# A change to a kernel

A Trainium2 kernel in Tile. Each change is traced through the code before it is run; then its result is given, and at the end why.

## The inputs

From the reference program:

~~~python
D_MODEL = 1024
BATCH = 1
SEQ = 512
DEPTH = 2
GRID_W = 64
CTX_LEN = 256
HEAD_DIM = 64
GROUP_W = D_MODEL // 4
N_HEADS = GROUP_W // HEAD_DIM
N_KV_HEADS = N_HEADS // 2
GQ = N_HEADS // N_KV_HEADS
KV_W = N_KV_HEADS * HEAD_DIM
IN_W = 5 * GROUP_W + 2 * (GROUP_W + 2 * KV_W)
SHORT_CONV = 3
CONF_CONV = 31
WINDOW = 128
Q_BLOCK = 128
N_EXPERTS = 16
EXPERT_FF = D_MODEL
CAPACITY_FACTOR = 2
ROPE_THETA = 10000.0
EPS = 1e-6
DEPTH_2 = 1
ROPE_THETA_2 = 500000.0
D_FF = 2816
MLA_HEADS = 8
MLA_Q_RANK = 256
MLA_KV_RANK = 128
MLA_NOPE = 64
MLA_ROPE = 32
MLA_V = 64
MLA_WIDTH = MLA_HEADS * MLA_V
DIFF_HEADS = 4
DIFF_HEAD_DIM = 64
DIFF_ROT = DIFF_HEAD_DIM // 4
DIFF_WIDTH = DIFF_HEADS * 2 * DIFF_HEAD_DIM
IN_SPLITS = (MLA_Q_RANK, MLA_KV_RANK, MLA_ROPE, DIFF_WIDTH, DIFF_WIDTH, DIFF_WIDTH, D_MODEL, D_MODEL)
IN_COLS = sum(IN_SPLITS)
_first_inputs = second_inputs
_narrow_inputs = second_inputs
_drawn_inputs = setup_inputs
def setup_inputs(seed=0):
    out = dict(first_inputs(seed))
    for name, value in second_inputs(seed + 1).items():
        if name != "x":
            out[name + "_2"] = value
    return out
def setup_inputs(seed=0):
    import zlib
    import numpy as np
    out = dict(_drawn_inputs(seed))
    spreads = {}
    factors = {'sink': 8.0,
     'q_norm_g': 8.0,
     'k_norm_g': 8.0,
     'diff_lam_q2_2': 7.208,
     'diff_lam_k2_2': 7.208}
    for name, (base, spread) in spreads.items():
        noise = np.random.default_rng([zlib.crc32(name.encode()), seed]).standard_normal(out[name].shape)
        drawn = base * np.exp(spread * noise) if base else spread * noise
        out[name] = __import__('jax').numpy.asarray(drawn.astype(out[name].dtype))
    for name, factor in factors.items():
        out[name] = (out[name] * factor).astype(out[name].dtype)
    return out
~~~

## The kernel

This version passes the check below. Parts that the changes do not touch are left out, as marked.

~~~python
from contextlib import ExitStack
import concourse.bass as bass
import concourse.tile as tile
from concourse import mybir
F32 = mybir.dt.float32
F32R = mybir.dt.float32r
BF = mybir.dt.bfloat16
I32 = mybir.dt.int32
U32 = mybir.dt.uint32
AF = mybir.ActivationFunctionType
ALU = mybir.AluOpType
AX = mybir.AxisListType
PSUM = bass.MemoryType.PSUM
DRAM = bass.MemoryType.DRAM
D = 1024
S = 512
C = 256
# ... lines 18 to 25 stand in the diff
PI_PARTS = (6.28125, 0.0019350051879882812, 3.0199159819e-07)
PV = {}
_n = 0
for _name, _w in (
    ("n1", 16), ("n2", 16), ("c", 16), ("adab", 96), ("cwa", 12), ("cwb", 124), ("cbb", 4),
    ("lng", 4), ("lnb", 4), ("router", 256), ("f1n", 8), ("mixn", 8), ("f2n", 8), ("mqn", 2),
    ("mkn", 1), ("subln", 1),
):
    PV[_name] = (_n, _w)
    _n += _w
NPV = _n
CT = {}
_n = 0
for _name, _w in (
    ("ident", 128), ("mgt", 128), ("mlt", 128), ("cos", 256), ("sin", 256), ("iota", 512),
    ("half", 1), ("quar", 1), ("invf", 24),
):
    CT[_name] = (_n, _w)
    _n += _w
NCT = _n
RV = {}
_n = 0
for _name, _w in (("qkg", 256), ("sink", 8)):
    RV[_name] = (_n, _w)
    _n += _w
NRV = _n
def MARK(_):
    pass
class Kern:
    def __init__(self, tc, ctx, a):
        self.tc, self.nc, self.a = tc, tc.nc, a
        nc = self.nc
        self.const = ctx.enter_context(tc.tile_pool(name="const", bufs=1))
        self.xy = ctx.enter_context(tc.tile_pool(name="xy", bufs=2))
        self.wp = ctx.enter_context(tc.tile_pool(name="wp", bufs=NW))
# ... lines 61 to 71 left out
        self.cap = 2
# ... lines 73 to 77 left out
    def phase(self, **pools):
        es = ExitStack()
        for name, bufs in pools.items():
            setattr(self, name, es.enter_context(self.tc.tile_pool(name=self.nm(name), bufs=bufs)))
        return es
    def w8(self, shape, dt=F32, s="w", pool=None):
        return (pool or self.wp).tile([128] + list(shape), dt, name=self.nm(s), tag="w")
    def one(self, pool, shape, dt=F32, s="o", bufs=None):
        return pool.tile([128] + list(shape), dt, name=self.nm(s), tag=s, bufs=bufs)
    def t2(self, shape=(512,), dt=F32, s="t"):
        return self.t2p.tile([128] + list(shape), dt, name=self.nm(s), tag="t2")
    def p3(self, shape=(768,), dt=F32, s="p"):
        return self.p3p.tile([128] + list(shape), dt, name=self.nm(s), tag="p3")
    def sm(self, w, tag, dt=F32, bufs=None):
        return self.smp.tile([128, w], dt, name=self.nm(tag), tag=tag, bufs=bufs)
    def pa(self, shape=(512,)):
        return self.psa.tile([128] + list(shape), F32, name=self.nm("pa"), tag="pa")
    def pb(self, shape=(1024,)):
        return self.psb.tile([128] + list(shape), F32, name=self.nm("pb"), tag="pb")
    def load_consts(self):
        nc, a, const = self.nc, self.a, self.const
        self.pv = const.tile([128, NPV], F32, name="pv")
# ... lines 100 to 104 left out
        self.ident = self.ctv("ident")
        self.identb = const.tile([128, 128], BF, name="identb")
        nc.vector.tensor_copy(self.identb, self.ident)
        self.mgt = const.tile([128, 128], BF, name="mgtb")
        nc.vector.tensor_copy(self.mgt, self.ctv("mgt"))
        self.mlt = const.tile([128, 128], BF, name="mltb")
        nc.vector.tensor_copy(self.mlt, self.ctv("mlt"))
        self.junk = const.tile([128, 1024], BF, name="junk")
    def pvv(self, name, i0=0, n=None):
        o, w = PV[name]
        n = w - i0 if n is None else n
        return self.pv[:, o + i0:o + i0 + n]
    def ctv(self, name):
        o, w = CT[name]
        return self.ct[:, o:o + w]
# ... lines 120 to 123 left out
    def issue(self):
        shape, ap, kind = self.entries[self.nissued]
        pool = self.wp
        if kind == "x" and self.wx is not None and (self.nissued - self.w0) % (NW + NW2) >= NW:
            pool = self.wx
        t = self.w8(shape, pool=pool)
        self.nc.sync.dma_start(out=t, in_=ap)
        self.ring.append(t)
        self.nissued += 1
    def pump(self):
        while self.nissued < len(self.entries) and self.nissued - self.nfree < self.cap:
            if self.cap > NW and self.entries[self.nissued][2] != "x":
                break
            self.issue()
    def take(self):
        if not self.ring:
            self.issue()
        self.ntaken += 1
        return self.ring.pop(0)
# ... lines 143 to 154 stand in the diff
        return hi, lo
    def rsqrt(self, v, w):
        nc = self.nc
        y = self.sm(w, f"rsy{w}")
        t = self.sm(w, f"rst{w}")
        nc.vector.tensor_scalar(t.bitcast(I32), v.bitcast(I32), 1, None, op0=ALU.logical_shift_right)
        nc.vector.tensor_scalar(y.bitcast(I32), t.bitcast(I32), -1.0, float(0x5F3759DF),
                                op0=ALU.mult, op1=ALU.add)
        for _ in range(3):
            nc.vector.scalar_tensor_tensor(t, y, -0.5, v, op0=ALU.mult, op1=ALU.mult)
            nc.vector.tensor_tensor(t, t, y, op=ALU.mult)
            nc.vector.scalar_tensor_tensor(y, t, 1.5, y, op0=ALU.add, op1=ALU.mult)
        return y
    def rms_scale(self, src, nt):
        nc = self.nc
        ss = self.sm(nt, f"ss{nt}")
        for t in range(nt):
            nc.scalar.activation(out=self.junk, in_=src(t), func=AF.Square, accum_out=ss[:, t:t + 1])
        v = self.sm(nt, f"v{nt}")
        nc.vector.tensor_scalar(v, ss, 1.0 / D, EPS, op0=ALU.mult, op1=ALU.add)
        return self.rsqrt(v, nt)
    def split(self, src, hi, lo, eng=None):
        nc = self.nc
        nc.scalar.copy(hi, src)
        (eng or nc.gpsimd).tensor_tensor(lo, src, hi.bitcast(F32), op=ALU.subtract)
    def evac(self, out, in_):
        self.evn += 1
        if self.evn % 2:
            self.nc.scalar.copy(out, in_)
        else:
            self.nc.vector.tensor_copy(out, in_)
    def mm3(self, ps, l, r, first, last):
        nc = self.nc
        nc.tensor.matmul(ps, lhsT=l[0], rhs=r[0], start=first, stop=False)
        nc.tensor.matmul(ps, lhsT=l[0], rhs=r[1], start=False, stop=False)
        nc.tensor.matmul(ps, lhsT=l[1], rhs=r[0], start=False, stop=last)
# ... lines 191 to 203 left out
    def mods_round(self, l, r):
        MARK("mods_round")
        nc = self.nc
        ps = self.pa()
        for k in range(8):
            w = self.take()
            for g in range(4):
                nc.tensor.matmul(ps[32 * g:32 * g + 32, :], lhsT=self.sT[:, k, :], rhs=w[:, g * 512:(g + 1) * 512],
                                 start=(k == 0), stop=(k == 7))
            self.rel(1)
        md = self.t2()
        nc.scalar.copy(md, ps)
        pt = self.pa((4, 4, 32))
        for j in range(4):
            nc.tensor.transpose(pt[:, j].rearrange("p g m -> p (g m)"), md[:, j * 128:(j + 1) * 128], self.ident)
        for m in range(2):
            nc.vector.tensor_tensor(
                self.mods[l][:, m, r * 16:(r + 1) * 16].rearrange("p (g j) -> p g j", g=4),
                pt[:, :, :, m].rearrange("p j g -> p g j"),
                self.pvv("adab", l * 48 + r * 16, 16).rearrange("p (g j) -> p g j", g=4),
                op=ALU.add)
    def mod(self, l, m, i):
        return self.mods[l][:, m, i * 8:(i + 1) * 8]
    def affine(self, l, m, which):
        a = self.const.tile([128, 8], F32, name=self.nm("aff"))
        self.nc.vector.scalar_tensor_tensor(a, self.mod(l, m, 3 * which + 1), 1.0,
                                            self.pvv("n2" if which else "n1", l * 8, 8),
                                            op0=ALU.add, op1=ALU.mult)
        return a
    def row_bcast(self, vec, out, halves=None):
        nc = self.nc
        for h in range(2):
            ps = self.pa()
            for j in range(4):
                k = 4 * h + j
                nc.tensor.matmul(ps[:, j * 128:(j + 1) * 128], lhsT=vec[:, k:k + 1].to_broadcast([128, 128]),
                                 rhs=self.ident, start=True, stop=True)
            self.evac(out[:, h * 512:(h + 1) * 512], ps)
    def dense_entries(self, name, l, n0, n1, shape):
        for i in range(n0, n1):
            src = self.a[name][l, i] if l is not None else self.a[name][i]
            if len(shape) == 2:
                src = src.rearrange("p (a b) -> p a b", a=shape[0])
            self.entries.append((list(shape), src, "d"))
    def ada_entries(self, l, r):
        for k in range(8):
            self.entries.append(([2048], self.a["ada_w"][l * D + k * 128:l * D + (k + 1) * 128, r * 2048:(r + 1) * 2048], "a"))
    def expert_entries(self, l):
        for e in range(16):
            for nm in ("w_gate", "w_up", "w_down"):
                for q in range(4):
                    r0 = (l * 16 + e) * D + q * 256
                    self.entries.append(([2, 1024], self.a[nm][r0:r0 + 256, :].rearrange("(k p) f -> p k f", p=128), "x"))
# ... lines 257 to 264 stand in the diff
                self.ada_entries(1, 0)
            self.dense_entries("w_out", l, 0, 4, (4, 512))
            self.expert_entries(l)
        self.block2_entries()
    def block2_entries(self):
        def ffn(i):
            for f0, nf in ((0, 6), (6, 5)):
                for p in range(f0, f0 + nf):
                    self.dense_entries(f"f{i}g", None, p, p + 1, (8, 256))
                    self.dense_entries(f"f{i}u", None, p, p + 1, (8, 256))
                for h in range(2):
                    for q in range(3):
                        n = 4 if f0 == 0 or q < 2 else 2
                        r = (2 * f0 + 4 * q) * 128
                        self.entries.append(([n, 512], self.a[f"f{i}d"][r:r + n * 128, h * 512:(h + 1) * 512]
                                             .rearrange("(k p) f -> p k f", p=128), "d"))
        ffn(1)
        self.dense_entries("z0", None, 0, 2, (4, 416))
        self.dense_entries("wuq", None, 0, 1, (2, 768))
        self.dense_entries("wukv", None, 0, 1, (1, 1024))
        self.dense_entries("zd", None, 0, 6, (4, 512))
        for j in range(8):
            self.dense_entries("zg", None, j, j + 1, (8, 256))
            if j % 2 == 0:
                self.dense_entries("proj", None, j // 2, j // 2 + 1, (16, 128))
        self.dense_entries("wout2", None, 0, 4, (4, 512))
        ffn(2)
    def load_x(self, src, srcc):
        nc = self.nc
        if src is not None:
            self.x = [self.xy.tile([128, 2, 1024], F32, name=self.nm("x"), tag="xy") for _ in range(2)]
            for t in range(4):
                nc.scalar.dma_start(out=self.xt(t), in_=src[t * 128:(t + 1) * 128, :])
# ... lines 298 to 305 left out
    def first_block(self):
# ... lines 307 to 310 left out
        nc.scalar.activation(out=self.sT[:, :, 0:2], in_=self.pvv("c").rearrange("p (k m) -> p k m", m=2), func=AF.Silu)
        self.mods = [self.const.tile([128, 2, 48], F32, name=f"mods{l}") for l in range(2)]
        self.pump()
        self.rope_angles()
        es = self.phase(t2p=4)
        self.mods_round(0, 0)
        es.close()
        for l in range(2):
            self.layer(l)
    def layer(self, l):
# ... lines 321 to 327 stand in the diff
        hT = []
        for m, nt, src in T:
            A = self.affine(l, m, 0)
            B = self.mod(l, m, 0)
            r = self.rms_scale(src, nt)
            for t in range(nt):
                nc.vector.tensor_scalar(src(t), src(t), r[:, t:t + 1], None, op0=ALU.mult)
            n = nt * 128
            hi = self.one(self.hp, (8, n), F32R, f"hh{m}")
            lo = self.one(self.hp, (8, n), F32R, f"hl{m}")
            sel = lambda t: (lambda k: t[:, k])
            self.norm_T(src, nt, lambda k: A[:, k:k + 1], lambda k: B[:, k:k + 1], sel(hi), sel(lo))
            hT.append((sel(hi), sel(lo)))
        yT = [self.xy.tile([128, 4, 512], F32, name=self.nm("y"), tag="xy") for _ in range(2)]
        y = [lambda k: yT[k // 4][:, k % 4]]
# ... lines 343 to 363 stand in the diff
        self.moe(l, T)
    def conv_group(self, l, hT, y, last):
        MARK("conv_group")
        nc = self.nc
# ... lines 368 to 441 stand in the diff
            for t in range(nt):
                nc.vector.tensor_scalar(zs[t], zs[t], mv3[:, t, 0:1], r[:, t:t + 1], op0=ALU.subtract, op1=ALU.mult)
            for ch in range(2):
                pp = self.pa()
                for t in range(nt):
                    nc.tensor.transpose(pp[:, t * 128:(t + 1) * 128], zs[t][:, ch * 128:(ch + 1) * 128], self.ident)
                nc.scalar.activation(out=y[m](2 + ch), in_=pp[:, :n], func=AF.Silu,
                                     scale=self.pvv("lng", l * 2 + ch, 1), bias=self.pvv("lnb", l * 2 + ch, 1))
    def qkv_group(self, l, hT, last):
# ... lines 451 to 453 left out
        qcT = self.one(self.att, (2, 2, 256), s="qcT") if not last else None
        kT = [self.one(self.att, (2, 768), s=f"kT{i}") for i in range(2)]
        V = self.one(self.att, (6, 2, 128), s="V")
        W = [self.take_hl() for _ in range(2)]
        order = [(0, t) for t in range(NX)] + [(1, t) for t in range(NC)]
        cosb = self.ctv("cos").rearrange("p (t d) -> p t d", t=4)
        sinb = self.ctv("sin").rearrange("p (t a b i) -> p t a b i", t=4, a=2, b=2)
        for kind in range(2):
            if kind == 1:
                W = [self.take_hl() for _ in range(2)]
            for m, t in order:
                c0 = 256 if (m == 1 and last) else 0
                pp = self.pa()
                for k in range(8):
                    self.mm3(pp[:, c0:512], [h(k)[:, t * 128:(t + 1) * 128] for h in hT[m]],
                             [w[:, k % 4, c0:512] for w in W[k // 4]], k == 0, k == 7)
                kt = t + 4 * m
                nc.scalar.copy(V[:, kt, kind, :], pp[:, 384:512])
                h0 = c0 // 64
                nh = 6 - h0
                src = pp[:, c0:384]
                if kind == 1:
                    sq = self.t2((nh, 64), s="sq")
                    nc.scalar.activation(out=sq.rearrange("p h d -> p (h d)"), in_=src, func=AF.Square)
                    ss = self.sm(nh, f"hs{nh}")
# ... lines 479 to 489 left out
                    src = qk.rearrange("p h d -> p (h d)")
# ... lines 491 to 494 left out
                if m == 0:
# ... lines 496 to 499 left out
                    t2 = self.t2((6, 2, 2, 16), s="r2")
# ... lines 501 to 524 left out
    def soft(self, ps, n, scale, sink=None, lam=None):
# ... lines 526 to 542 left out
        if sink is not None:
            es = self.sm(2, "es")
# ... lines 545 to 581 left out
    def attn_window(self, l, kq, y):
        MARK("attn_window")
        nc = self.nc
        qT, _, kT, V = kq
        for n in range(4):
            lo, hi = max(0, n - 1), min(3, n + 1)
# ... lines 588 to 613 left out
    def attn_global(self, l, kq, y):
        MARK("attn_global")
        nc = self.nc
        qT, _, kT, V = kq
# ... lines 618 to 631 left out
    def attn_ctx(self, l, kq, y):
        MARK("attn_ctx")
        nc = self.nc
        _, qcT, kT, V = kq
        for kind in range(2):
            for n in range(2):
                PTs = []
                for kv in range(2):
                    ps = []
                    for g in range(2):
                        p = self.pa()
                        nc.tensor.matmul(p[:, 0:256], lhsT=qcT[64 * g:64 * g + 64, kind, kv, n * 128:(n + 1) * 128],
                                         rhs=kT[kind][64 * g:64 * g + 64, kv, 512:768], start=True, stop=True)
                        ps.append(p)
                    P = self.soft(ps, 256, 0.125, self.rvv("sink", l * 4 + 2 * kv, 2) if kind == 0 else None)
                    PTs.append(self.pT(P, 256))
                self.pv_out(V, kind, PTs, [4, 5], lambda g, n=n, kind=kind: y(4 + 2 * kind + g)[:, n * 128:(n + 1) * 128])
    def out_proj(self, l, y, T):
# ... lines 650 to 652 left out
        for m, nt, _ in T:
            n = nt * 128
            hi = self.one(self.yo, (8, n), F32R, f"yh{m}")
            lo = self.one(self.yo, (8, n), F32R, f"yl{m}")
            for k in range(8):
                self.split(y[m](k), hi[:, k], lo[:, k])
            yh.append((hi, lo))
        if l == 0:
            self.load_x(self.a["x"], self.a["ctx"])
        else:
            self.load_x(self.xsave, None)
        g1 = []
        for m, nt, _ in T:
# ... lines 666 to 673 stand in the diff
                    for k in range(8):
                        self.mm3(pp, [z[:, k, t * 128:(t + 1) * 128] for z in yh[m]],
                                 [w[:, k % 4] for w in W[k // 4]], k == 0, k == 7)
                    f = self.t2()
                    nc.vector.tensor_tensor(f, pp, g1[m][:, h * 512:(h + 1) * 512], op=ALU.mult)
                    xs = src(t)[:, h * 512:(h + 1) * 512]
                    nc.gpsimd.tensor_tensor(xs, xs, f, op=ALU.add)
    def route(self, l, m, nt, src):
        MARK("route")
        nc = self.nc
        cap = nt * 128 // 8
        dup = 128 // cap
        n = nt * 128
        A = self.affine(l, m, 1)
        B = self.mod(l, m, 3)
        r = self.rms_scale(src, nt)
        xs = self.one(self.rt, (nt, 1024), s="xs")
        xd = self.dram.tile([n, 1024], F32, name=self.nm("xd"))
        for t in range(nt):
            x_ = xs[:, t]
            nc.vector.tensor_scalar(x_, src(t), r[:, t:t + 1], None, op0=ALU.mult)
            nc.scalar.dma_start(out=xd[t * 128:(t + 1) * 128, :], in_=x_)
        hT = self.one(self.rt, (8, n), s="h2T")
        for k in range(8):
            ps = self.pa()
            for t in range(nt):
                nc.tensor.transpose(ps[:, t * 128:(t + 1) * 128], xs[:, t, k * 128:(k + 1) * 128], self.ident)
            if k % 2:
                nc.vector.tensor_scalar(hT[:, k], ps[:, :n], A[:, k:k + 1], B[:, k:k + 1], op0=ALU.mult, op1=ALU.add)
            else:
                nc.scalar.activation(out=hT[:, k], in_=ps[:, :n], func=AF.Identity,
                                     scale=A[:, k:k + 1], bias=B[:, k:k + 1])
        lg = self.pa((nt, 16))
# ... lines 707 to 740 left out
        ig = self.sm(32, f"ig{m}", bufs=1)
        nc.vector.tensor_copy(ig, pt[:, 0:32])
        gi = self.sm(16, f"gi{m}", I32, bufs=1)
        nc.vector.tensor_scalar(gi, ig[:, 0:16], float(dup), self.ctv("half" if dup == 2 else "quar"),
                                op0=ALU.mult, op1=ALU.add)
        return dict(A=A, B=B, ig=ig, gi=gi, xd=xd, dup=dup, cap=cap, m=m, nt=nt)
    def gather(self, R, e):
        nc = self.nc
        dup, cap = R["dup"], R["cap"]
        w = 1024 // dup
        g = self.t2((w,), s="gat")
        nc.gpsimd.indirect_dma_start(
            out=g, out_offset=None, in_=R["xd"].rearrange("t (h w) -> (t h) w", h=dup),
            in_offset=bass.IndirectOffsetOnAxis(ap=R["gi"][:, e:e + 1], axis=0))
        nj = w // 128
        ps = self.pa()
        for j in range(nj):
            nc.tensor.transpose(ps[:, j * 128:(j + 1) * 128], g[:, j * 128:(j + 1) * 128], self.ident)
        X = self.t2((8, cap), s="X")
        Xv = X.rearrange("p (h j) c -> p h j c", h=dup)
        pv = ps[:, :w].rearrange("p (j h c) -> p h j c", j=nj, h=dup)
        bc = lambda v: v.rearrange("p (h j) -> p h j", h=dup)[:, :, :, None].to_broadcast([128, dup, nj, cap])
        nc.vector.tensor_tensor(Xv, pv, bc(R["A"]), op=ALU.mult)
        nc.vector.tensor_tensor(Xv, Xv, bc(R["B"]), op=ALU.add)
        return X
    def expert_up(self, R, X, Wg, Wu):
        nc = self.nc
        dup, cap = R["dup"], R["cap"]
        w = 1024 // dup
        pp = self.pb((2, 512)) if dup == 2 else self.pa((2, 256))
        for i, W in enumerate((Wg, Wu)):
            for k in range(8):
                for h in range(dup):
                    nc.tensor.matmul(pp[h * cap:(h + 1) * cap, i, 0:w], lhsT=X[:, k], rhs=W[k // 2][:, k % 2, h * w:(h + 1) * w],
                                     start=(k == 0), stop=(k == 7))
# ... lines 776 to 781 stand in the diff
            nc.tensor.transpose(pt[:, j * 128:(j + 1) * 128], s[:, j * 128:(j + 1) * 128], self.ident)
        hT = self.t2((nj, dup, cap), s="hT")
        self.evac(hT.rearrange("p j h c -> p (j h c)"), pt[:, :w])
        return hT
    def expert_down(self, R, e, hT, Wd, Y, g2):
        nc = self.nc
        dup, cap = R["dup"], R["cap"]
        w = 1024 // dup
        nj = w // 128
        py = self.pa()
        for k in range(8):
            for h in range(dup):
                nc.tensor.matmul(py[h * cap:(h + 1) * cap, 0:w], lhsT=hT[:, k % nj, k // nj],
                                 rhs=Wd[k // 2][:, k % 2, h * w:(h + 1) * w], start=(k == 0), stop=(k == 7))
        per = dup
        o = (e % per) * cap
        for h in range(dup):
            sl = slice(h * cap, (h + 1) * cap)
            nc.vector.scalar_tensor_tensor(Y[o:o + cap, h * w:(h + 1) * w], py[sl, 0:w], R["ig"][sl, 16 + e:17 + e],
                                           g2[sl, h * w:(h + 1) * w], op0=ALU.mult, op1=ALU.mult)
    def combine(self, R, e, Y, src):
        nc = self.nc
        dup, cap, nt = R["dup"], R["cap"], R["nt"]
        n = nt * 128
        yh = self.one(self.yp, (2, 1024), F32R, "Yh")
        self.split(Y, yh[:, 0], yh[:, 1])
        oh = self.t2((n,), F32R, s="oh")
        for d in range(dup):
            sl = slice(d * cap, (d + 1) * cap)
            ee = e - dup + 1 + d
            nc.vector.tensor_scalar(oh[sl], self.ctv("iota")[sl, :n], R["ig"][sl, ee:ee + 1], None, op0=ALU.is_equal)
        for t in range(nt):
            for h in range(2):
                ps = self.pa()
                for i in range(2):
                    nc.tensor.matmul(ps, lhsT=oh[:, t * 128:(t + 1) * 128], rhs=yh[:, i, h * 512:(h + 1) * 512],
                                     start=(i == 0), stop=(i == 1))
                xs = src(t)[:, h * 512:(h + 1) * 512]
                nc.vector.tensor_tensor(xs, xs, ps, op=ALU.add)
    def moe(self, l, T):
        MARK("moe")
        nc = self.nc
        ew = self.phase(wx=NW2)
        self.w0 = self.nfree
        es = self.phase(t2p=10)
        er = self.phase(rt=1)
        R, g2 = [], []
        for m, nt, src in T:
            R.append(self.route(l, m, nt, src))
        er.close()
        ey = self.phase(yp=1)
        for m, nt, src in T:
            g = self.one(self.yp, (1024,), s=f"g2{m}")
            self.row_bcast(self.mod(l, m, 5), g)
            g2.append(g)
        MARK("experts")
# ... lines 838 to 859 stand in the diff
        if l == 0:
            self.xsave = self.dram.tile([512, 1024], F32, name="xsave")
            for t in range(4):
                nc.scalar.dma_start(out=self.xsave[t * 128:(t + 1) * 128, :], in_=self.xt(t))
        ey.close()
        es.close()
        ew.close()
    def rope_angles(self):
        MARK("rope_angles")
        nc, const = self.nc, self.const
        es = self.phase(rp=1)
# ... lines 871 to 875 left out
        ang = self.one(self.rp, (4, 24), s="ang")
        nc.vector.tensor_tensor(ang, pf[:, :, None].to_broadcast([128, 4, 24]),
                                self.ctv("invf")[:, None, :].to_broadcast([128, 4, 24]), op=ALU.mult)
        kk = self.one(self.rp, (4, 24), s="kk")
        big = 12582912.0
        nc.vector.tensor_scalar(kk, ang, 1.0 / TWO_PI, big, op0=ALU.mult, op1=ALU.add)
        nc.vector.tensor_scalar(kk, kk, big, None, op0=ALU.subtract)
        for cst in PI_PARTS:
            nc.vector.scalar_tensor_tensor(ang, kk, -cst, ang, op0=ALU.mult, op1=ALU.add)
# ... lines 885 to 888 left out
        nc.vector.tensor_scalar(cs, ang, TWO_PI / 4, None, op0=ALU.add)
        nc.vector.tensor_scalar(w, cs, pi_f, -TWO_PI, op0=ALU.is_gt, op1=ALU.mult)
        nc.vector.tensor_tensor(cs, cs, w, op=ALU.add)
        for z in (cs, ang):
# ... lines 893 to 916 left out
    def rotate(self, which, t, src, dst, nh, h):
# ... lines 918 to 921 left out
        t2 = self.t2((nh, w), s="r2")
# ... lines 923 to 926 left out
        nc.gpsimd.tensor_tensor(dst, t1, t2, op=ALU.add)
    def normed_T(self, gain):
        nc = self.nc
        r = self.rms_scale(self.xt, NX)
        hi = self.one(self.hp, (8, 512), F32R, "hh")
        lo = self.one(self.hp, (8, 512), F32R, "hl")
        es = self.phase(xsp=1)
# ... lines 934 to 939 left out
    def row_norm(self, name, out):
# ... lines 941 to 943 left out
        es = self.phase(rw=1)
# ... lines 945 to 949 left out
    def ffn(self, gain):
        MARK("ffn")
        nc = self.nc
        es = self.phase(t2p=8, hp=1)
        hT = self.normed_T(gain)
# ... lines 955 to 957 left out
        for nf in (12, 10):
            for p in range(nf // 2):
                Wg = self.take_hl()
                Wu = self.take_hl()
                for q in range(2):
                    pg, pu = self.pa(), self.pa()
# ... lines 964 to 970 left out
            for h in range(2):
                acc = [self.pb((2, 512)) for _ in range(2)]
                for q in range(3):
                    n = min(4, nf - 4 * q)
                    W = self.take_hl()
# ... lines 976 to 985 left out
    def mix(self):
        MARK("mix")
        nc = self.nc
        es = self.phase(t2p=6, hp=1)
        hT = self.normed_T("mixn")
# ... lines 991 to 994 left out
        V = self.xy.tile([128, 4, 512], F32, name="Vm", tag="xyc", bufs=1)
        tile_T = lambda t: [h[:, :, t * 128:(t + 1) * 128] for h in hT]
        def z_group(n, tail):
            W = [self.take_hl() for _ in range(2)]
# ... lines 999 to 1004 left out
        ep = self.phase(ptp=2, p3p=3)
# ... lines 1006 to 1009 left out
        ch = self.one(self.cp, (3, 512), F32R, "ch")
        cl = self.one(self.cp, (3, 512), F32R, "cl")
        def tail0(t, pp):
            ss = self.sm(2, "ss2")
# ... lines 1014 to 1034 left out
            sl = slice(t * 128, (t + 1) * 128)
# ... lines 1036 to 1038 left out
        W = self.take_hl()
        for t in range(NX):
            sl = slice(t * 128, (t + 1) * 128)
# ... lines 1042 to 1046 left out
            pv = pp[:, 0:768].rearrange("p (h d) -> p h d", h=8)
# ... lines 1048 to 1054 left out
        W = self.take_hl()
# ... lines 1056 to 1060 left out
        for t in range(NX):
            sl = slice(t * 128, (t + 1) * 128)
# ... lines 1063 to 1066 left out
        for n in range(4):
            nk = (n + 1) * 128
            for p in range(4):
                ps = []
                for g in range(2):
                    h = 2 * p + g
                    s_ = self.pa()
# ... lines 1074 to 1089 left out
            def f(t, pp):
                o = self.t2(s="dq")
                nc.scalar.copy(o, pp)
                v = lambda a: a.rearrange("p (h d) -> p h d", h=8)[:, :, 0:16]
                self.rotate("diff", t, v(pp), v(o), 8, 8)
                pt = self.pa((4, 128))
                for j in range(4):
                    nc.tensor.transpose(pt[:, j], o[:, j * 128:(j + 1) * 128], self.ident)
                self.evac(qk[i][:, :, t * 128:(t + 1) * 128], pt)
# ... lines 1099 to 1102 left out
        for n in range(4):
            nk = (n + 1) * 128
            po = self.pb((4, 128))
            for h in range(4):
                ps = []
                for g in range(2):
                    s_ = self.pa()
                    sl = slice(64 * g, 64 * g + 64)
# ... lines 1111 to 1123 left out
            ss = self.sm(4, "ss4d")
# ... lines 1125 to 1136 left out
        eo = self.phase(op=1)
# ... lines 1138 to 1145 left out
        for j in range(8):
# ... lines 1147 to 1154 left out
            for i in range(2):
# ... lines 1156 to 1158 left out
                th = self.t2(s="th")
# ... lines 1160 to 1164 left out
        for h in range(2):
            W = [self.take_hl() for _ in range(2)]
# ... lines 1167 to 1174 left out
    def second_block(self):
# ... lines 1176 to 1179 left out
        es = self.phase(fin=1)
# ... lines 1181 to 1191 left out
def layout(i):
    import numpy as np
    f = np.float32
    def part(v):
        return np.ascontiguousarray(v).reshape(-1, 128).T
# ... lines 1197 to 1202 left out
    c2 = np.stack([i["c"][0].reshape(8, 128), i["c_ctx"].reshape(8, 128)], 1).reshape(16, 128).T
    cwa = np.concatenate([i["conv_a_w"][l][:, h * 128:(h + 1) * 128].T for l in range(2) for h in range(2)], 1)
    cwb = np.concatenate([i["conv_b_w"][l][:, h * 128:(h + 1) * 128].T for l in range(2) for h in range(2)], 1)
    rt = i["router_w"].reshape(2, 8, 128, 16).transpose(2, 0, 1, 3).reshape(128, 256)
    p = dict(n1=part(i["norm1_g"]), n2=part(i["norm2_g"]), c=c2, adab=part(i["ada_b"]), cwa=cwa, cwb=cwb,
             cbb=part(i["conv_b_b"]), lng=part(i["conv_ln_g"]), lnb=part(i["conv_ln_b"]), router=rt,
             f1n=part(i["ffn1_norm_2"]), mixn=part(i["mix_norm_2"]), f2n=part(i["ffn2_norm_2"]),
             mqn=part(i["mla_q_norm_2"]), mkn=part(i["mla_kv_norm_2"]), subln=part(i["diff_subln_2"]))
    o["pv"] = np.ascontiguousarray(np.concatenate([p[n] for n in PV], 1))
    qkg = np.concatenate([np.concatenate([i["q_norm_g"][l], i["k_norm_g"][l]]) for l in range(2)])
    o["rowv"] = np.concatenate([qkg, i["sink"].reshape(-1)])[None]
    o["lamv"] = np.concatenate([i[f"diff_lam_{n}_2"][0] for n in ("q1", "k1", "q2", "k2")])[None]
    j = np.arange(128)
    row = (np.arange(S) // 64).astype(f)
    col = (np.arange(S) % 64).astype(f)
    inv = (f(10000.0) ** (-np.arange(16, dtype=f) / f(16))).astype(f)
    ang = np.concatenate([row[:, None] * inv, row[:, None] * inv, col[:, None] * inv, col[:, None] * inv], 1).astype(np.float64)
    sgn = np.concatenate([-np.ones(16), np.ones(16), -np.ones(16), np.ones(16)])
    tok = lambda v: v.reshape(4, 128, 64).transpose(1, 0, 2).reshape(128, 256)
    iv = [float(500000.0) ** (-2.0 * np.arange(h) / (2 * h)) for h in (16, 8)]
    k = dict(ident=np.eye(128), mgt=np.where(j[None] > j[:, None], NEG, 0.0), mlt=np.where(j[None] < j[:, None], NEG, 0.0),
             cos=tok(np.cos(ang)), sin=tok(np.sin(ang) * sgn), iota=np.tile(np.arange(512.0), (128, 1)),
             half=(j // 64)[:, None], quar=(j // 32)[:, None], invf=np.tile(np.concatenate(iv), (128, 1)))
    o["cst"] = np.concatenate([k[n] for n in CT], 1).astype(f)
    wi = i["w_in"].reshape(2, 8, 128, 2304)
    gw = 256
    ca = lambda g, c: wi[..., g * gw + c * 128:g * gw + (c + 1) * 128]
    ent = []
    for c in range(2):
        ent.append(np.concatenate([ca(3, c), ca(4, c)], -1))
    for c in range(2):
        ent.append(np.concatenate([ca(1, c), ca(2, c)], -1))
    ent.append(np.concatenate([ca(0, 0), ca(0, 1)], -1))
    ent = [e.transpose(0, 2, 1, 3).reshape(2, 128, 2048) for e in ent]
    for g in range(2):
        for kk in range(2):
            ent.append(wi[:, kk * 4:kk * 4 + 4, :, 1280 + g * 512:1280 + (g + 1) * 512].transpose(0, 2, 1, 3).reshape(2, 128, 2048))
    o["w_in"] = np.ascontiguousarray(np.stack(ent, 1))
    wo = i["w_out"]
    rows = [wo[:, r * 128:(r + 1) * 128] for r in range(4)]
    for kind in range(2):
        for g in range(2):
            b = 512 + kind * 256
            rows.append(np.concatenate([wo[:, b + g * 64:b + g * 64 + 64], wo[:, b + 128 + g * 64:b + 128 + g * 64 + 64]], 1))
    wo = np.stack(rows, 1)
    o["w_out"] = np.ascontiguousarray(np.stack(
        [wo[:, kk * 4:kk * 4 + 4, :, h * 512:(h + 1) * 512].transpose(0, 2, 1, 3).reshape(2, 128, 2048)
         for h in range(2) for kk in range(2)], 1))
    o["posi"] = np.ascontiguousarray(i["positions_2"][0].reshape(4, 128).T)
    o["final_g"] = i["final_g"][None]
    o["final_norm"] = i["final_norm_2"][None]
    def stat(w, per):
        k = w.shape[0] // 128
        n = w.shape[1] // per
        return np.ascontiguousarray(w.reshape(k, 128, n, per).transpose(2, 1, 0, 3).reshape(n, 128, k * per))
    def mov(w, per, kk=4):
        k = w.shape[0] // 128
        n = w.shape[1] // per
        return np.ascontiguousarray(w.reshape(k // kk, kk, 128, n, per).transpose(3, 0, 2, 1, 4).reshape(n * (k // kk), 128, kk * per))
# ... lines 1262 to 1288 left out
~~~

## The check

Each version is built for the chip and then run in the instruction-level simulator with its race detector on. The run must end, and the outputs must be finite and agree with the reference within bounds. A version can fail by a data race, a semaphore race, a deadlock, NaN or inf, wrong values, a read of memory that it has not written, or a refusal by the build. The simulator fills memory that was never written with NaN and refuses most reads of bytes that still belong to an earlier tile. Tile gives a tile its slot at its first write; tiles of one tag take their slots in the order in which the code first writes them, while other ready work may be reordered; a deadlock over slots is found when the kernel is built. The race detector takes semaphore waits and drains, with what follows from them, as order. Queue order serves between TensorE's matmuls and transposes, except in the row-tile case below; on another engine it does not order a compute instruction's write after an earlier compute instruction's read, whatever the distance. It also counts as data races, when nothing orders them, two engines on one PSUM bank and 32-partition quadrant, reads included; two matmuls from different row tiles of one tiling mode into one bank and quadrant; and two Pool instructions in which different Q7 cores both read or both write the same 16 partitions, the cores being counted from each operand's start partition. A wait on an engine's compute instruction covers its earlier compute instructions. Most reads of SBUF or PSUM bytes last written under another tensor's name are refused, padding included.

## Change 1, to the kernel above

~~~diff
--- before.py
+++ after.py
@@ -18,8 +18,8 @@
 NX = 4
 NC = 2
 EPS = 1e-6
-NW = 6
-NW2 = 7
+NW = 5
+NW2 = 8
 NEG = -1.0e30
 TWO_PI = 6.283185307179586
 LAM_INIT = 0.8 - 0.6
@@ -143,12 +143,12 @@
     def rel(self, n):
         self.nfree += n
         self.pump()
-    def take_hl(self):
+    def take_hl(self, pool=None):
         nc = self.nc
         w = self.take()
         shape = list(w.shape[1:])
-        hi = self.w8(shape, F32R, "wh")
-        lo = self.w8(shape, F32R, "wl")
+        hi = self.w8(shape, F32R, "wh", pool)
+        lo = self.w8(shape, F32R, "wl", pool)
         nc.scalar.copy(hi, w)
         nc.gpsimd.tensor_tensor(lo, w, hi.bitcast(F32), op=ALU.subtract)
         self.rel(1)
@@ -257,8 +257,8 @@
     def all_entries(self):
         self.ada_entries(0, 0)
         for l in range(2):
+            self.dense_entries("w_in", l, 5, 9, (4, 512))
             self.dense_entries("w_in", l, 0, 5, (8, 256))
-            self.dense_entries("w_in", l, 5, 9, (4, 512))
             self.ada_entries(l, 1)
             self.ada_entries(l, 2)
             if l == 0:
@@ -321,7 +321,7 @@
         nc = self.nc
         last = l == 1
         T = [(0, NX, self.xt), (1, NC, self.ct_)]
-        es = self.phase(t2p=12, p3p=3)
+        es = self.phase(t2p=8, p3p=3)
         ea = self.phase(att=1)
         eh = self.phase(hp=1)
         MARK("norm")
@@ -343,21 +343,22 @@
         if not last:
             ycT = self.xy.tile([128, 8, 256], F32, name=self.nm("yc"), tag="xyc", bufs=1)
             y.append(lambda k: ycT[:, k])
-        self.conv_group(l, hT, y, last)
         kq = self.qkv_group(l, hT, last)
-        eh.close()
-        ep = self.phase(ptp=4)
-        self.mods_round(l, 1)
+        ep = self.phase(ptp=3)
         self.attn_window(l, kq, y[0])
-        self.mods_round(l, 2)
         self.attn_global(l, kq, y[0])
         if not last:
+            self.attn_ctx(l, kq, y[1])
+        self.conv_group(l, hT, y, last)
+        self.mods_round(l, 1)
+        self.mods_round(l, 2)
+        if not last:
             self.mods_round(1, 0)
-            self.attn_ctx(l, kq, y[1])
         ep.close()
+        eh.close()
         ea.close()
         T = T[:1] if last else T
-        eo = self.phase(yo=1)
+        eo = self.phase(yo=1, wo=4)
         self.out_proj(l, y, T)
         eo.close()
         es.close()
@@ -368,74 +369,64 @@
         sets = [(0, 512)] if last else [(0, 512), (1, 256)]
         hb = self.sm(62, "hb")
         nc.vector.tensor_scalar(hb, self.pvv("cwb", l * 62, 62), 0.5, None, op0=ALU.mult)
-        acc = {}
+        def two(w, m, n):
+            out = []
+            for q in range(2):
+                pp = self.pa()
+                for k in range(8):
+                    self.mm3(pp[:, :n], [t[:, k, q * 128:(q + 1) * 128] for t in w],
+                             [h(k) for h in hT[m]], k == 0, k == 7)
+                out.append(pp)
+            return out
         for ch in range(2):
             w = self.take_hl()
             for m, n in sets:
-                pp = self.pb((2, 512))
-                for q in range(2):
-                    for k in range(8):
-                        self.mm3(pp[:, q, :n], [t[:, k, q * 128:(q + 1) * 128] for t in w],
-                                 [h(k) for h in hT[m]], k == 0, k == 7)
+                pv, pg = two(w, m, n)
                 th = self.t2((n,))
-                nc.scalar.activation(out=th, in_=pp[:, 1, :n], func=AF.Tanh, scale=0.5)
+                nc.scalar.activation(out=th, in_=pg[:, :n], func=AF.Tanh, scale=0.5)
                 u = self.p3((n + 30,), s="u")
                 nc.gpsimd.memset(u[:, 0:15], 0.0)
                 nc.gpsimd.memset(u[:, n + 15:], 0.0)
-                nc.vector.scalar_tensor_tensor(u[:, 15:15 + n], th, 1.0, pp[:, 0, :n], op0=ALU.add, op1=ALU.mult)
-                ac = self.t2((n,), s="cacc")
-                eng = nc.vector
-                eng.tensor_scalar(ac, u[:, 0:n], hb[:, ch * 31:ch * 31 + 1], self.pvv("cbb", l * 2 + ch, 1),
-                                  op0=ALU.mult, op1=ALU.add)
+                nc.vector.scalar_tensor_tensor(u[:, 15:15 + n], th, 1.0, pv[:, :n], op0=ALU.add, op1=ALU.mult)
+                ac = y[m](2 + ch)
+                nc.vector.tensor_scalar(ac, u[:, 0:n], hb[:, ch * 31:ch * 31 + 1], self.pvv("cbb", l * 2 + ch, 1),
+                                        op0=ALU.mult, op1=ALU.add)
                 for j in range(1, 31):
-                    eng.scalar_tensor_tensor(ac, u[:, j:j + n], hb[:, ch * 31 + j:ch * 31 + j + 1], ac,
-                                             op0=ALU.mult, op1=ALU.add)
-                acc[m, ch] = ac
-        ps_ = {}
-        cps = {}
+                    nc.vector.scalar_tensor_tensor(ac, u[:, j:j + n], hb[:, ch * 31 + j:ch * 31 + j + 1], ac,
+                                                   op0=ALU.mult, op1=ALU.add)
         for ch in range(2):
             w = self.take_hl()
             for m, n in sets:
-                pp = self.pb((2, 512))
-                for q in range(2):
-                    for k in range(8):
-                        self.mm3(pp[:, q, :n], [t[:, k, q * 128:(q + 1) * 128] for t in w],
-                                 [h(k) for h in hT[m]], k == 0, k == 7)
+                pc, ph = two(w, m, n)
                 ac = self.t2((n,))
-                nc.scalar.copy(ac, pp[:, 0, :n])
+                nc.scalar.copy(ac, pc[:, :n])
                 u = self.p3((n + 2,), s="u")
                 nc.gpsimd.memset(u[:, 0:1], 0.0)
                 nc.gpsimd.memset(u[:, n + 1:], 0.0)
-                nc.vector.tensor_tensor(u[:, 1:1 + n], ac, pp[:, 1, :n], op=ALU.mult)
-                cv = self.t2((n,))
+                nc.vector.tensor_tensor(u[:, 1:1 + n], ac, ph[:, :n], op=ALU.mult)
+                cv = y[m](ch)
                 wa = lambda j: self.pvv("cwa", l * 6 + ch * 3 + j, 1)
                 nc.vector.tensor_scalar(cv, u[:, 0:n], wa(0), None, op0=ALU.mult)
                 for j in (1, 2):
                     nc.vector.scalar_tensor_tensor(cv, u[:, j:j + n], wa(j), cv, op0=ALU.mult, op1=ALU.add)
-                cps[m, ch] = cv
         w = self.take_hl()
-        for ch in range(2):
-            for m, n in sets:
-                pp = self.pa()
-                for k in range(8):
-                    self.mm3(pp[:, :n], [t[:, k, ch * 128:(ch + 1) * 128] for t in w],
-                             [h(k) for h in hT[m]], k == 0, k == 7)
-                nc.vector.tensor_tensor(y[m](ch), cps[m, ch], pp[:, :n], op=ALU.mult)
+        for m, n in sets:
+            for ch, pp in enumerate(two(w, m, n)):
+                nc.vector.tensor_tensor(y[m](ch), y[m](ch), pp[:, :n], op=ALU.mult)
         for m, n in sets:
             nt = n // 128
             mv = self.sm(nt * 2, f"mv{nt}")
             mv3 = mv.rearrange("p (t s) -> p t s", s=2)
-            zs = []
+            z2 = [self.t2((2, 256), s="z") for _ in range(nt // 2)]
+            zs = [z2[t // 2][:, t % 2] for t in range(nt)]
             for t in range(nt):
                 pp = self.pa()
                 for ch in range(2):
-                    nc.tensor.transpose(pp[:, ch * 128:(ch + 1) * 128], acc[m, ch][:, t * 128:(t + 1) * 128], self.ident)
+                    nc.tensor.transpose(pp[:, ch * 128:(ch + 1) * 128], y[m](2 + ch)[:, t * 128:(t + 1) * 128], self.ident)
                 st = self.sm(6, "bst")
                 nc.vector.bn_stats(out=st, in_=pp[:, 0:256])
                 nc.vector.bn_aggr(out=mv3[:, t], in_=st)
-                z = self.t2((256,), s="z")
-                nc.scalar.copy(z, pp[:, 0:256])
-                zs.append(z)
+                nc.scalar.copy(zs[t], pp[:, 0:256])
             v = self.sm(nt, f"v{nt}")
             nc.vector.tensor_scalar(v, mv3[:, :, 1], EPS, None, op0=ALU.add)
             r = self.rsqrt(v, nt)
@@ -666,8 +657,9 @@
             g = self.one(self.yo, (1024,), s=f"g1{m}")
             self.row_bcast(self.mod(l, m, 2), g)
             g1.append(g)
+        Ws = [[self.take_hl(self.wo if h else None) for _ in range(2)] for h in range(2)]
         for h in range(2):
-            W = [self.take_hl() for _ in range(2)]
+            W = Ws[h]
             for m, nt, src in T:
                 for t in range(nt):
                     pp = self.pa()
@@ -776,6 +768,11 @@
         s = self.t2((w,), s="s")
         nc.scalar.activation(out=s, in_=pp[:, 0, 0:w], func=AF.Silu)
         nc.vector.tensor_tensor(s, s, pp[:, 1, 0:w], op=ALU.mult)
+        return s
+    def expert_T(self, R, s):
+        nc = self.nc
+        dup, cap = R["dup"], R["cap"]
+        w = 1024 // dup
         nj = w // 128
         pt = self.pa()
         for j in range(nj):
@@ -838,22 +835,34 @@
         Y = [None, None]
         self.cap = NW + NW2
         self.pump()
+        X = [self.gather(r, 0) for r in R]
+        pend = []
         for e in range(16):
-            X = [self.gather(r, e) for r in R]
             Wg = [self.take() for _ in range(4)]
             Wu = [self.take() for _ in range(4)]
-            hT = [self.expert_up(r, x, Wg, Wu) for r, x in zip(R, X)]
+            ss = [self.expert_up(R[0], X[0], Wg, Wu)]
+            Xn = [self.gather(R[0], e + 1)] if e < 15 else []
+            for f in pend:
+                f()
+            pend = []
+            if len(R) > 1:
+                ss.append(self.expert_up(R[1], X[1], Wg, Wu))
+                if e < 15:
+                    Xn.append(self.gather(R[1], e + 1))
             self.rel(8)
+            X = Xn
             Wd = [self.take() for _ in range(4)]
-            for r, h in zip(R, hT):
+            for r, s_ in zip(R, ss):
                 m = r["m"]
                 if e % r["dup"] == 0:
                     Y[m] = self.one(self.yp, (1024,), s=f"Y{m}", bufs=2 - m)
-                self.expert_down(r, e, h, Wd, Y[m], g2[m])
+                self.expert_down(r, e, self.expert_T(r, s_), Wd, Y[m], g2[m])
                 if r is R[-1]:
                     self.rel(4)
                 if e % r["dup"] == r["dup"] - 1:
-                    self.combine(r, e, Y[m], T[m][2])
+                    pend.append(lambda r=r, e=e, y_=Y[m], src=T[m][2]: self.combine(r, e, y_, src))
+        for f in pend:
+            f()
         self.wx = None
         self.cap = 2
         self.pump()
~~~

### Trace

1. The hunks in order.
- `NW` 6→5, `NW2` 7→8: pool `wp` (tag "w") has 5 slots and `wx` has 8; `cap` in `moe` stays 13.
- `take_hl(pool)`: `hi` and `lo` may come from another pool; the raw tile still comes from `wp`.
- `all_entries`: `w_in` 5..9 now precede 0..5.
- `layer`: `t2p` 12→8 and `ptp` 4→3. The order becomes qkv, attention, conv, mods. `hp` closes later, and a new pool `wo=4` appears.
- `conv_group`: `pb` is replaced by two `pa` tiles, accumulators live in `y`, and `z` tiles are paired.
- `out_proj`: all four `take_hl` calls come first, two of them into `wo`.
- `expert_up` is split into `expert_up` and `expert_T`.
- `moe`: gathers run one expert ahead and combines are deferred.

2. Does the stream order match the takes? `qkv_group` takes 4 entries of shape (4,512), `conv_group` 5 of (8,256), and the mods rounds 8+8(+8 for l=0). `w_out` takes 4. `all_entries` lists 5..9, 0..5, ada(l,1), ada(l,2), ada(1,0), w_out, which agrees.

3. The `wp` slots with `NW = 5`: do they suffice? Outside the experts `cap = 2`. In `take_hl` the `hi` copy on ScalarE and the `lo` subtract on GpSimd come first, then `self.rel(1)` issues the next raw DMA.
- At the start of `qkv_group`, raws A and B are resident.
- `W = [self.take_hl() for _ in range(2)]` gives the first-write order A, B, hiA, loA, C, hiB, loB, D.
- A frees once loA is written. Slots: A, B, hiA, loA make 4, and C takes the fifth. A frees, and hiB takes that slot.
- Resident now: B, hiA, loA, C, hiB, which is 5. loB needs a sixth.

4. What could free a slot for loB?
- B is read by `nc.gpsimd.tensor_tensor(lo, w, hi.bitcast(F32), ...)`, which is the write of loB itself.
- C is read only by the `take_hl` under `if kind == 1`. Its hiC comes after loB in tag order and also needs a slot.
- hiA and loA are read by `mm3(... [w[:, k % 4, c0:512] for w in W[k // 4]] ...)` for k=0..3 of every `(m, t)` in `order`, six tiles. They free only after the last tile.

5. Can all six k=0..3 groups run without loB?
- Each `(m, t)` accumulates into its own `pp = self.pa()`. At k=4, the second matmul of `mm3` reads `r[1]` = loB.
- This escape needs TensorE to run k=0..3 of six tiles ahead of k=4, holding six open `pa` tiles.
- The Trainium skill, "PSUM — Partial Sum Buffer", gives 8 banks of 2 KiB per partition. A `pa` tile is 512 fp32, one bank, and a `pb` tile is 1024 fp32, two banks.
- `acc = [self.pb((2, 512)) for _ in range(2)]` in `ffn` holds two `pb` tiles live, so `psb` takes at least 4 banks. That leaves `psa` at most 4.
- So tiles t=0..3 at most can be opened, and none finishes without loB. Tiles (1,0) and (1,1) get no `pa` slot, so hiA and loA never free.
- The cycle: loB waits for a "w" slot, the slot waits for the last reader of hiA, and that reader waits for k=4..7 of an earlier `pa` tile, which reads loB.

6. Cross-check with the old constant. With 6 slots loB takes the sixth, B frees, and D takes that slot, leaving hiA, loA, hiB, loB, C, D. The peak is exactly 6, matching `NW = 6`, so the count leaves no slack for 5.

7. Could C be held back so that loB gets the slot? Tiles of one tag are first written in code order, and C's `dma_start` in `pump` precedes hiB and loB. `self.cap = 2` is unchanged. After `rel(1)`, `nissued - nfree` is 1 < 2, so C is issued. Its kind is "d", so `pool = self.wp`. The call in `qkv_group` passes no pool.

8. Is space exceeded first? Each "w" slot is 2048 fp32 = 8 KiB, and each `t2` slot 2 KiB.
- `wp` saves 8 KiB and `t2p` saves 8 KiB.
- `hp` holds hh0 and hl0 at 16 KiB each and hh1 and hl1 at 8 KiB each, 48 KiB in all. It now coexists with `ptp=3`, whose tile shape is in lines left out. If a `pT` tile is 768 fp32, `ptp` adds 9 KiB against 16 KiB saved.
- In `out_proj`, `wo` adds 32 KiB after `att` and `hp` have closed, a net growth of 16 KiB. `yo` holds 48+8 KiB; `att` held at least 4+12+6 KiB plus `qT`, beside 48 KiB of `hp`.
- In `moe`, `wp` plus `wx` stays at 13 slots.
- The totals cannot be formed from the printed lines, and no printed number shows an overflow.
- Pools close in reverse order: `ep`, `eh`, `ea`.

9. `out_proj` slots. h=0 repeats the two-`take_hl` pattern in `wp`: A, B, hiA, loA, C, hiB, then loB waits. C frees only when loC is written into `wo`, so a way out depends on ScalarE and GpSimd reordering there. The same pattern recurs in `ffn` (`Wg`, `Wu`) and `mix`, all later than step 5.

10. `conv_group`.
- `ac = y[m](2 + ch)` and `cv = y[m](ch)` are first written by `tensor_scalar` before any read.
- Attention writes chunks 4..7, as `y(4 + 2 * kind + g)` shows, so the regions are disjoint.
- The Silu overwrite of `y[m](2 + ch)` follows the transposes that read it through tracked tile dependencies.
- `two` holds 2 `pa` tiles. ScalarE reads `pg` and VectorE reads `pv` in separate banks, each VectorE op having one PSUM input.
- `z2` is 512 fp32 per tile, the existing slot size. `zs[t]` for t=0..3 maps to (0,0), (0,1), (1,0), (1,1), and each is written before `tensor_scalar` reads it.

11. `moe`.
- With dup=2, e=1 queues a combine of `Y0` (bufs 2). It runs at e=2, before that trip's new `Y0`.
- With dup=4, `Y1` (bufs 1) is combined at e=4, ahead of the new `Y1` write. The e=15 combines run in the final `for f in pend`.
- The lambda binds `r`, `e` and `y_` by default arguments.
- The `t2` tiles live at once, counted in code order, stay within `t2p=10`.
- The 5+8 split follows `% 13 >= NW`, consistent with both pool sizes.

12. Weighing. The slot cycle of steps 3–7 arises at the first `take_hl` pair of layer 0. It follows from tag order and the bank count on every schedule, and slot deadlocks are found at build. A space refusal from `hp` with `ptp`, or from `wo`, is possible but not shown by the printed lines, so it ranks second. The forecast is a deadlock over the "w" slots.

Verdict before the run: it deadlocks (chance of passing: 6 in 100).

### Result

The version deadlocked.

~~~text
DeadlockException: Deadlock detected!
Tile wl91_425 (needed by I-427, InstTensorTensor from kernel.py::153) is waiting for a slot of tag 'w' of pool 'wp' (bufs=5); all of that tag's slots are held by w26_206, w89_422, wh87_418, wh90_424, wl88_419.
If the tiles on a line above must be live at the same time, raise bufs= for their tag or give some of them another tag.
  line 1294, in kernel: with tile.TileContext(nc) as tc:
~~~

## Trying a fix

Step 3 found this: hiA and loA are `wh87_418` and `wl88_419`, B is `w26_206`, C is `w89_422`, hiB is `wh90_424`, and `wl91_425` is loB. Step 7's early C is the surplus holder; a repair must write it after loB, keeping five slots.

~~~diff
--- before.py
+++ after.py
@@ -311,4 +311,5 @@
         nc.scalar.activation(out=self.sT[:, :, 0:2], in_=self.pvv("c").rearrange("p (k m) -> p k m", m=2), func=AF.Silu)
         self.mods = [self.const.tile([128, 2, 48], F32, name=f"mods{l}") for l in range(2)]
+        self.cap = 1
         self.pump()
         self.rope_angles()
@@ -865,5 +866,5 @@
             f()
         self.wx = None
-        self.cap = 2
+        self.cap = 1
         self.pump()
         if l == 0:
~~~

With `cap` 1, C is written after loB and takes B's slot, so the peak is hiA, loA, B, hiB, loB: five. `out_proj` and the `ffn` pairs count the same, and the experts still use 13. No bytes are added. The risks are space totals and tile counts of `t2p=8`, `ptp=3` or `wo` that the deadlock may have hidden, partly in left-out lines; passing seems likelier than not. Chance of passing: 74 in 100.

The patched version passed the check.

The run confirms that five slots suffice in the simulator once `cap` is 1 outside the experts; it was not run on a chip. The patch cures the fault, and gives up the second raw tile queued ahead there. "a repair must write it after loB, keeping five slots" is too strong: by the count of step 6 a sixth slot also serves, as `NW = 6` did before the change. The hunks were not tested singly.

## Why change 1 failed

In `qkv_group` the second `take_hl()` of a pair needs the first call's two split tiles, its own raw tile and its own two split tiles at once, which is five slots. Every later raw tile that `pump` queues before the second `lo` adds one. `NW = 6` had covered the one that `self.cap = 2` queues; the change took that slot and left the prefetch. The bank count of step 5 rests on the Trainium skill, "PSUM — Partial Sum Buffer".

On a chip. The build stops while the instructions are being ordered, so no program exists and nothing reaches a chip.

The trace in hindsight. Steps 3, 5 and 7 decided it, and they hold. Step 5 bounded `psa` at 4 banks from `ffn`'s two `pb` tiles, since the PSUM pool sizes are left out. Step 8 guessed the `pT` tile shape and left the space open; the patched version adds no bytes and passes, so the space fits. Step 9 left the `out_proj` pair open: in the patched version those lines pass with five slots, because raw C is now written after loB. The pass also bears out steps 10 and 11 in the simulator, the 5+8 split included.

To carry over. When a change lowers `bufs` for a shared tag, or writes more of its tiles ahead, list that tag's first writes in code order, prefetched tiles included, and count the tiles live at the peak. An instruction that reads one tile of the tag and writes another needs both slots at once.
